# A change to a kernel

A Trainium2 kernel in raw Bass. Each change is traced through the code before it is run; then its result is given, and at the end why.

## The inputs

From the reference program:

~~~python
D_MODEL = 2048
BATCH = 1
SEQ = 256
DEPTH = 1
HEAD_DIM = 64
N_FOX_HEADS = 16
N_DIL_HEADS = 16
FOX_WIDTH = N_FOX_HEADS * HEAD_DIM
DIL_WIDTH = N_DIL_HEADS * HEAD_DIM
MIX_WIDTH = FOX_WIDTH + DIL_WIDTH
ROPE_THETA = 500000.0
ROPE_DIM = HEAD_DIM // 4
DILATED_PAIRS = ((128, 1), (512, 4), (2048, 16))
Q_BLOCK = 128
PEER_HEADS = 8
PEER_N_KEYS = 128
PEER_N_EXPERTS = PEER_N_KEYS * PEER_N_KEYS
PEER_KEY_DIM = 256
PEER_HALF = PEER_KEY_DIM // 2
PEER_TOPK = 16
PEER_TOKEN_BLOCK = 128
RMS_EPS = 1e-6
IN_COLS = 3 * FOX_WIDTH + N_FOX_HEADS + 3 * DIL_WIDTH
MIX_WIDTH_2 = D_MODEL
SWA_WIDTH = 3 * MIX_WIDTH_2 // 8
SWA_HEADS = SWA_WIDTH // HEAD_DIM
SWA_KV_HEADS = SWA_HEADS // 3
SWA_GROUP = SWA_HEADS // SWA_KV_HEADS
WINDOW = 128
SWA_BLOCK = 128
REL_BUCKETS = 32
REL_MAX_DIST = 128
GLA_WIDTH = 3 * MIX_WIDTH_2 // 8
GLA_HEADS = 4
GLA_DV = GLA_WIDTH // GLA_HEADS
GLA_DK = GLA_DV // 2
GLA_LOWRANK = 16
GLA_CHUNK = 64
GATE_NORMALIZER = 16.0
GATE_LOG_MIN = -1.0
def setup_inputs(seed=0):
    out = dict(first_inputs(seed))
    for name, value in second_inputs(seed + 1).items():
        if name != "x":
            out[name + "_2"] = value
    return out
def setup_inputs(seed=0):
    import zlib
    import numpy as np
    out = dict(_drawn_inputs(seed))
    spreads = {}
    factors = {'fox_out_gain': 4.153,
     'dil_out_gain': 3.711,
     'ffn_norm_gain': 22.267,
     'swa_sinks_2': 8.0,
     'gla_gate_b_2': 3.729,
     'gla_norm_2': 10.525,
     'sb_out_norm_2': 8.475,
     'swa_out_norm_2': 4.149,
     'norm_mlp_2': 2.997}
    for name, (base, spread) in spreads.items():
        noise = np.random.default_rng([zlib.crc32(name.encode()), seed]).standard_normal(out[name].shape)
        drawn = base * np.exp(spread * noise) if base else spread * noise
        out[name] = __import__('jax').numpy.asarray(drawn.astype(out[name].dtype))
    for name, factor in factors.items():
        out[name] = (out[name] * factor).astype(out[name].dtype)
    return out
~~~

## The kernel

This version passes the check below. Parts that the changes do not touch are left out, as marked.

~~~python
from contextlib import ExitStack
import numpy as np
import concourse.bass as bass
from concourse import mybir
ALU = mybir.AluOpType
ACT = mybir.ActivationFunctionType
F32 = mybir.dt.float32
F32R = mybir.dt.float32r
BF16 = mybir.dt.bfloat16
U32 = mybir.dt.uint32
AX = mybir.AxisListType.X
P = 128
S = 256
NT = S // P
D = 2048
KT = D // P
HD = 64
EPS = 1e-6
NEG = -1e30
SUB = 8
RING = 4
WIDE = 512
IN1 = 6160
# ... lines 24 to 30 stand in the diff
PH, TOPK, NKEY = 8, 16, 128
HALF_J = 64
N1, NB1 = 440, 14
N2, NB2 = 428, 12
PEER_ROUNDS, MLP_ROUNDS = 8, 4
C_IDENT, C_IOTA = 0, 128
K_UTRI, K_ONES, K_SUF, K_GTRI, K_GBLK, K_COS, K_SIN, K_HALF, K_MASK, K_COUNT, K_STRICT = (
# ... lines 38 to 83 left out
def build(nc, a, out):
    ctx = ExitStack()
    with ctx:
        def sb(name, shape, dt=F32, stack=ctx):
            return stack.enter_context(nc.sbuf_tensor(name, shape, dt))
        def sem(name):
            return ctx.enter_context(nc.semaphore(name))
# ... lines 91 to 96 left out
        back = sb("back", [P, NT, WIDE])
        stats = sb("stats", [P, 4, 16])
        big = sb("big", [P, 18464])
        proj1 = big[:, 0:NT * IN1].rearrange("p (t n) -> p t n", t=NT)
# ... lines 101 to 106 stand in the diff
        skT = big[:, 8192:10240].rearrange("p (g n) -> p g n", g=16)
        sc = big[:, 10240:14336].rearrange("p (t g n) -> p t g n", t=NT, g=16)
        cand = big[:, 14336:16384]
        top_v = big[:, 0:512].rearrange("p (t g k) -> p t g k", t=NT, g=16)
        top_i = big[:, 512:1024].rearrange("p (t g k) -> p t g k", t=NT, g=16)
        top_f = big[:, 1024:1536].rearrange("p (t g k) -> p t g k", t=NT, g=16)
        best_v = big[:, 1536:1792].rearrange("p (t g k) -> p t g k", t=NT, g=PH)
# ... lines 114 to 137 left out
        with ExitStack() as part:
# ... lines 139 to 144 left out
            c_rest = sb("c_rest", [16, S], F32, part)
            c_mid = sb("c_mid", [16, S], BF16, part)
# ... lines 147 to 156 stand in the diff
            mask_b = sb("mask_b", [P, 3 * P], BF16, part)
            fbias = sb("fbias", [P, 16], F32, part)
# ... lines 159 to 162 left out
            gw = sb("gw", [33, 384], F32, part)
            blT = sb("blT", [33, S], F32, part)
            k_end = sb("k_end", [P, NT, 2, 384], F32, part)
            with ExitStack() as fox:
# ... lines 167 to 176 stand in the diff
            sbz = sb("sbz", [P, 4, 3 * P], F32, part)
            sbt = sb("sbt", [P, 4, 3 * P], F32, part)
            sbb = sb("sbb", [P, 4, 3 * P], F32, part)
            sb1 = sb("sb1", [P, 4, 3 * P], F32, part)
        ps = ctx.enter_context(nc.psum_tensor("ps", [P, 8, 512], F32))
        ps_flat = ps[:].rearrange("p b n -> p (b n)")
        rel_rows = nc.dram_tensor("rel_rows", (SWA_H, P, TW + 1), F32, kind="Internal").ap()
        hid_rows = nc.dram_tensor("hid_rows", (4 * PEER_ROUNDS, P, NT * WIDE), F32, kind="Internal").ap()
        ident = fix[:, C_IDENT:C_IDENT + P]
        iota = fix[:, C_IOTA:C_IOTA + P]
        def KC(at, n=P):
            return kc[:, at:at + n]
        raw_loaded = [sem(f"raw_loaded{i}") for i in range(RING)]
        hi_made, lo_made, chunk_used = sem("hi_made"), sem("lo_made"), sem("chunk_used")
        copied_out, added_out = sem("copied_out"), sem("added_out")
        hid_turned, hid_full = sem("hid_turned"), sem("hid_full")
        hid_hi, hid_lo = sem("hid_hi"), sem("hid_lo")
        spilled, reloaded = sem("spilled"), sem("reloaded")
        fix_loaded, kc_loaded, x_loaded = sem("fix_loaded"), sem("kc_loaded"), sem("x_loaded")
        gain_loaded, small_loaded, stats_set = sem("gain_loaded"), sem("small_loaded"), sem("stats_set")
        rows_stored, bias_loaded = sem("rows_stored"), sem("bias_loaded")
        squared, var_made, rooted, normed = sem("squared"), sem("var_made"), sem("rooted"), sem("normed")
        x_turned, x_hi_made, x_lo_made = sem("x_turned"), sem("x_hi_made"), sem("x_lo_made")
        qk_turned, qk_copied, scored = sem("qk_turned"), sem("qk_copied"), sem("scored")
        max_made, exp_made, counted = sem("max_made"), sem("exp_made"), sem("counted")
        p_turned, p_copied, pv_made, head_out = sem("p_turned"), sem("p_copied"), sem("pv_made"), sem("head_out")
        gate_abs, gate_soft, gate_log = sem("gate_abs"), sem("gate_soft"), sem("gate_log")
        cum_made, cum_copied, roped = sem("cum_made"), sem("cum_copied"), sem("roped")
        pick_made, c_split = sem("pick_made"), sem("c_split")
        act_step, dve_step, pool_step = sem("act_step"), sem("dve_step"), sem("pool_step")
        masks_made, rel_ready, rel_made, row_copied = sem("masks_made"), sem("rel_ready"), sem("rel_made"), sem("row_copied")
        pq_turned, pq_copied, sc_made, sc_copied = sem("pq_turned"), sem("pq_copied"), sem("sc_made"), sem("sc_copied")
        gate_diff, gate_exp, chosen_made = sem("gate_diff"), sem("gate_exp"), sem("chosen_made")
        ch_turned, ch_copied = sem("ch_turned"), sem("ch_copied")
        one1_made, is2_made, one2_made, g_summed, g_copied = sem("one1_made"), sem("is2_made"), sem("one2_made"), sem("g_summed"), sem("g_copied")
        bl_turned, bl_copied, gpre_made = sem("bl_turned"), sem("bl_copied"), sem("gpre_made")
        gla_abs, gla_soft, gla_log = sem("gla_abs"), sem("gla_soft"), sem("gla_log")
        gla_sum, gla_exp, gla_ops = sem("gla_sum"), sem("gla_exp"), sem("gla_ops")
        gla_dec, gla_decexp = sem("gla_dec"), sem("gla_decexp")
        gt_made, gt_copied, gs_made, gs_masked = sem("gt_made"), sem("gt_copied"), sem("gs_made"), sem("gs_masked")
# ... lines 217 to 222 stand in the diff
        blocks = acts = adds = 0
        for name, nb, kind in (("in1", NB1, "act"), ("out1", 4, "add"), ("query", 4, "act"),
                               ("peer", 8 * PEER_ROUNDS, "both"),
                               ("in2", NB2, "act"), ("out2", 4, "add"), ("mlp", 8 * MLP_ROUNDS, "both")):
            sections[name] = (blocks, acts, adds, nb)
            blocks += nb
            acts += {"act": nb, "add": 0, "both": nb // 2}[kind]
            adds += {"act": 0, "add": nb, "both": nb // 2}[kind]
        all_blocks, all_acts, all_adds = blocks, acts, adds
        def after(name):
            b, x, y, nb = sections[name]
            kind = {"in1": (1, 0), "query": (1, 0), "in2": (1, 0), "out1": (0, 1), "out2": (0, 1)}.get(name, (.5, .5))
# ... lines 235 to 250 stand in the diff
        def static(v):
            return isinstance(v, int)
        whole = [(0, D)]
        mix1_segs = [(0, 1024), (1024, 1024)]
        mix2_segs = [(0, 768)] + [(768 + GLA_V * i, GLA_V) for i in range(GLA_H)] + [(1536, 512)]
        norms = [(h, mix, whole), (mix, mix, mix1_segs), (h, mix, whole), (h, h, whole),
                 (h, mix, whole), (mix, mix, mix2_segs), (h, mix, whole), (h, h, whole)]
        block = ctx.enter_context(nc.Block())
        @block.sync
        def _(sp):
# ... lines 261 to 266 left out
            def gemm(name, w):
                b0, _, _, nb = sections[name]
                def blk(b, parity):
                    for c in range(SUB):
                        load(b0 + b, c, w[b, c])
                over_blocks(sp, nb, blk)
# ... lines 273 to 309 left out
        def _(pool):
            steps = [0]
            def step(ins):
                steps[0] += 1
                ins.then_inc(pool_step, 1)
                pool.wait_ge(pool_step, steps[0])
# ... lines 316 to 335 left out
            for half in range(2):
                base = 32 * half
                def batch(n, slot, half=half, base=base):
                    pool.wait_ge(is2_made, base + n + 1)
                    at = bass.ds(8 * n, 8)
# ... lines 341 to 391 left out
        def _(act):
            steps = [0]
            def step(ins):
                steps[0] += 1
                ins.then_inc(act_step, 1)
                act.wait_ge(act_step, steps[0])
            def norm(k):
# ... lines 399 to 407 left out
                if k == 5:
                    act.wait_ge(head_out, FOX_H + DIL_H + SWA_H + SB_H)
                    act.wait_ge(go_copied, GLA_H * NT)
# ... lines 411 to 418 left out
            def turn_hi(k):
                for g in range(8):
                    act.wait_ge(x_turned, 8 * k + g + 1)
                    act.activation(x_hi[:, 2 * g:2 * g + 2, :].rearrange("p k s -> p (k s)"), ps[:, 4 + g % 2, :],
                                   ACT.Copy).then_inc(x_hi_made, 1)
            def drain(B, parity, n, dst):
                act.wait_ge(chunk_used, SUB * (B + 1))
# ... lines 426 to 432 stand in the diff
                def blk(b, parity):
                    for c in range(SUB):
# ... lines 435 to 441 stand in the diff
                b0 = sections[name][0]
                def one(r):
                    for i in range(8):
                        B = b0 + 8 * r + i
                        for c in range(SUB):
                            if c == 3 and 1 <= i <= 4:
                                act.wait_ge(chunk_used, SUB * B)
# ... lines 449 to 453 left out
                                last.then_inc(copied_out, 1)
# ... lines 455 to 474 left out
            def exp_head(i, sink=None):
# ... lines 476 to 479 left out
                src, scale = (ps[:, 4 + i % 2], HD ** -0.5) if sink is None else (biased[:, i % 2], 1.0)
                act.activation(prob[:, i % 2, 0:P], src[:, 0:P], ACT.Exp, bias=s[:, 1, 0:1],
                               scale=scale, accum_out=s[:, 2, 0:1])
                last = act.activation(prob[:, i % 2, P:3 * P], src[:, P:3 * P], ACT.Exp, bias=s[:, 1, 1:2],
                                      scale=scale, accum_out=s[:, 2, 1:2])
# ... lines 485 to 518 left out
            b0, c0, _, _ = sections["peer"]
# ... lines 520 to 569 left out
            def beside(base, half):
                def extra(pos):
                    pos += base
                    if half == 0 and pos == 12:
                        reload(0)
                    if half == 0 and pos == 56:
                        act.wait_ge(gate_diff, 1)
                        act.activation(big[:, 1536:1792], big[:, 1536:1792], ACT.Exp).then_inc(gate_exp, 1)
                    if half == 0 and pos == 71:
                        act.wait_ge(ch_turned, 3)
                        for s in range(3):
                            act.activation(chosenT[:, s, :], ps[:, 4 + s // 2, S * (s % 2):S * (s % 2) + S], ACT.Copy).then_inc(ch_copied, 1)
                    for n in batches_at(half, pos - 4):
                        copy_gates(half, n)
# ... lines 584 to 594 left out
            with act.Fori(0, 2) as r:
# ... lines 596 to 598 left out
            act.wait_ge(rel_made, 1)
            act.activation(relrow[:], ps[0:SWA_H, 0, 0:TW + 1], ACT.Copy).then_inc(row_copied, 1)
# ... lines 601 to 636 stand in the diff
                    copy_qk(first + n)
                if 1 <= n <= SB_H:
                    i = n - 1
                    act.wait_ge(sb_abs, i + 1)
                    step(act.activation(sbt[:, i % 4], sbt[:, i % 4], ACT.Exp, scale=-1.0))
                    act.activation(sbt[:, i % 4], sbt[:, i % 4], ACT.Ln, bias=1.0).then_inc(sb_soft, 1)
                if 3 <= n <= SB_H + 2:
                    i = n - 3
# ... lines 645 to 652 stand in the diff
            turn_hi(5)
            rounds("mlp", 4 * PEER_ROUNDS, MLP_ROUNDS, ACT.Relu)
            norm(7)
        @block.vector
        def _(dve):
            V = nc.vector
            steps = [0]
            def step(ins):
                steps[0] += 1
                ins.then_inc(dve_step, 1)
                dve.wait_ge(dve_step, steps[0])
            gains_due = [16, 48, 64, 80, 96, 192, 208, 224]
            def norm(k):
                src, dst, segs = norms[k]
                dve.wait_ge(squared, k + 1)
                if len(segs) == 1:
                    V.tensor_scalar(stats[:, 1, :], stats[:, 0, :], 1.0 / D, EPS, ALU.mult, ALU.add).then_inc(var_made, 1)
                elif len(segs) == 2:
                    V.tensor_scalar(stats[:, 1, :], stats[:, 0, :], 1.0 / 1024, EPS, ALU.mult, ALU.add).then_inc(var_made, 1)
                else:
# ... lines 673 to 675 left out
                    V.tensor_scalar(var[:, :, 1:5], ssq[:, :, 1:5], 1.0 / GLA_V, EPS, ALU.mult, ALU.add).then_inc(var_made, 1)
# ... lines 677 to 686 left out
            def turn_lo(k):
                for g in range(8):
                    dve.wait_ge(x_hi_made, 8 * k + g + 1)
                    V.tensor_tensor(x_lo[:, 2 * g:2 * g + 2, :].rearrange("p k s -> p (k s)"), ps[:, 4 + g % 2, :],
                                    x_hi[:, 2 * g:2 * g + 2, :].rearrange("p k s -> p (k s)").bitcast(F32),
                                    ALU.subtract).then_inc(x_lo_made, 1)
            def add_block(B, parity, at):
                dve.wait_ge(chunk_used, SUB * (B + 1))
                for t in range(NT):
# ... lines 696 to 709 stand in the diff
                b0 = sections[name][0]
                def rest(r, i):
                    dve.wait_ge(hid_hi, h0 + 4 * r + i + 1)
                    pair = ps[:, 4 + 2 * (i % 2):6 + 2 * (i % 2), :].rearrange("p b n -> p (b n)")
                    V.tensor_tensor(a_lo[:, 4 * i:4 * i + 4, :].rearrange("p k s -> p (k s)"), pair,
                                    a_hi[:, 4 * i:4 * i + 4, :].rearrange("p k s -> p (k s)").bitcast(F32),
                                    ALU.subtract).then_inc(hid_lo, 1)
# ... lines 717 to 739 left out
            def max_swa(i):
# ... lines 741 to 743 left out
                s, src, dst = hs[:, i % 4], ps[:, 4 + i % 2], biased[:, i % 2]
# ... lines 745 to 883 left out
            def batch(half, n):
# ... lines 885 to 898 left out
                at = slice(8 * n, 8 * n + 8)
# ... lines 900 to 943 left out
            def beside(base, half):
                def extra(pos):
                    pos += base
                    if half == 0:
                        search(pos)
                    for n in batches_at(half, pos):
                        batch(half, n)
                    if half == 0 and pos == 124 or half == 1 and pos == 60:
                        dve.wait_ge(g_copied, 32 * half + 32)
# ... lines 953 to 963 left out
            with dve.Fori(0, 2) as r:
                phase(True, 8, r + 5, True, True, 1)
            phase(True, 8, 7, True, False, 1)
            add_block(b0 + 63, 1, 3)
# ... lines 968 to 974 stand in the diff
            dve.wait_ge(small_loaded, 16 * 7)
            dve.wait_ge(bias_loaded, 16)
            i0, i1 = FOX_H + DIL_H, FOX_H + DIL_H + SWA_H
            for n in range(i0 + 1, i1 + 3):
                if n <= i1:
                    max_swa(n - 1)
                if i0 + 2 <= n <= i1 + 1:
# ... lines 982 to 1029 stand in the diff
                    g = i1 + i
                    dve.wait_ge(scored, g + 1)
                    if i >= 4:
                        dve.wait_ge(pv_made, g - 3)
                    V.tensor_scalar(sbz[:, i % 4], ps[:, 4 + g % 2, 0:3 * P], HD ** -0.5, None, ALU.mult)
                    step(V.tensor_scalar(sbt[:, i % 4], ps[:, 4 + g % 2, 0:3 * P], -(HD ** -0.5), None, ALU.mult))
                    V.tensor_tensor(sbt[:, i % 4], sbt[:, i % 4], sbz[:, i % 4], ALU.max).then_inc(sb_abs, 1)
                if 3 <= n <= SB_H + 2:
                    i = n - 3
                    dve.wait_ge(sb_sum, i + 1)
                    V.tensor_tensor(sbb[:, i % 4], ps[:, i % 2, 0:3 * P], sbb[:, i % 4], ALU.add).then_inc(sb_add, 1)
                if 2 <= n <= SB_H + 1:
# ... lines 1042 to 1047 left out
                    V.tensor_tensor(sb1[:, i % 4, 2 * P:3 * P], sb1[:, i % 4, 2 * P:3 * P], KC(K_STRICT),
                                    ALU.mult).then_inc(sb_log, 1)
                if 4 <= n <= SB_H + 3:
# ... lines 1051 to 1053 left out
                    V.tensor_tensor(sbw[:, i % 4, 2 * P:3 * P], sbw[:, i % 4, 2 * P:3 * P], KC(K_STRICT),
                                    ALU.mult).then_inc(sb_w, 1)
                if n >= 6:
                    i = n - 6
                    g = i1 + i
                    dve.wait_ge(pv_made, g + 1)
                    for t in range(NT):
                        last = V.tensor_copy(mix[:, t, 1536 + HD * i:1536 + HD * i + HD], ps[:, 2 + g % 2, HD * t:HD * t + HD])
# ... lines 1062 to 1073 stand in the diff
            turn_lo(5)
            rounds("mlp", 4 * PEER_ROUNDS, MLP_ROUNDS)
            norm(7)
        @block.tensor
        def _(pe):
            mm = pe.matmul
            def turn(k, due):
                due()
                for g in range(8):
                    if g >= 2 or k > 0:
                        pe.wait_ge(x_lo_made, 8 * k + g - 1)
                    for kk in range(2):
                        for t in range(NT):
                            at = 2 * g + kk
# ... lines 1088 to 1090 left out
            def chunk(B, parity, c, n, hi, lo):
                pe.wait_ge(lo_made, SUB * B + c + 1)
                for kk in range(2):
# ... lines 1094 to 1096 left out
                    for t in range(NT):
                        o = ps[:, bank(parity, t), 0:n]
                        xh, xl = hi[:, k, t * P:t * P + P], lo[:, k, t * P:t * P + P]
                        mm(o, xh, wh, start=(k == 0), stop=False)
# ... lines 1101 to 1107 stand in the diff
                def blk(b, parity):
                    if not static(b) or b >= 2:
# ... lines 1110 to 1116 stand in the diff
                    pe.wait_ge(copied_out, acts + 4 * r + i + 1)
                    free = h0 + 4 * r + i - 1
                    if not static(free) or free > 0:
# ... lines 1120 to 1125 left out
                def one(r, first):
                    for i in range(8):
                        if i < 2 and first:
                            pe.wait_ge(copied_out, acts)
                            pe.wait_ge(added_out, adds)
                        elif 2 <= i < 6:
                            pe.wait_ge(copied_out, acts + 4 * r + i - 1)
                        else:
                            pe.wait_ge(added_out, adds + 4 * r + (i - 5 if i >= 6 else i - 1))
# ... lines 1135 to 1197 left out
            for n in range(heads + 3):
# ... lines 1199 to 1210 left out
                if n >= 3:
                    i = n - 3
                    at = FV + HD * i if i < FOX_H else DV + HD * (i - FOX_H)
# ... lines 1214 to 1219 left out
            for g in range(8):
                if g >= 2:
                    pe.wait_ge(pq_copied, g - 1)
                for kk in range(2):
                    for t in range(NT):
                        at = 2 * g + kk
# ... lines 1226 to 1238 left out
            b0, c0, d0, _ = sections["peer"]
# ... lines 1240 to 1282 left out
            def beside(base, half):
                def extra(pos):
                    pos += base
                    if half == 0 and pos == 67:
                        turn_chosen()
                    for n in batches_at(half, pos + 1):
                        batch(half, n)
                    if half == 0 and pos == 122 or half == 1 and pos == 58:
                        pe.wait_ge(g_copied, 32 * half + 32)
# ... lines 1292 to 1302 left out
            with pe.Fori(0, 2) as r:
                phase(True, 8, r + 5, True, True)
            phase(True, 8, 7, True, False)
            pe.wait_ge(rel_ready, 1)
# ... lines 1307 to 1314 stand in the diff
                if n < i1:
                    m = n - i0
                    turn_qk(n, proj2, AQ + HD * m, AK + HD * (m // SWA_G))
# ... lines 1318 to 1321 left out
                if n >= i0 + 3:
                    i = n - 3
# ... lines 1324 to 1373 stand in the diff
                    turn_qk(g, proj2, CQ + HD * n, CK + HD * n)
                if 1 <= n <= SB_H:
# ... lines 1376 to 1382 left out
                    mm(o[:, S:3 * P], k[:, P:S], q[:, P:S], start=True, stop=True).then_inc(scored, 1)
# ... lines 1384 to 1393 left out
                if 5 <= n <= SB_H + 4:
                    i = n - 5
                    at = CV + HD * i
                    pv(i1 + i, sb_w, i + 1, sbw[:, i % 4], proj2[:, 0, at:at + HD], proj2[:, 1, at:at + HD])
            turn(4, lambda: pe.wait_ge(mixed2, NT))
# ... lines 1399 to 1402 left out
def blocks_of(w, n):
    k, m = w.shape
    return w.reshape(k // 256, 2, P, m // n, n).transpose(3, 0, 2, 1, 4)
def kernel(**inputs):
    import concourse.bacc as _bacc
    from concourse.bass_utils import run_bass_kernel_spmd as _run
    w = {k: np.asarray(v) for k, v in inputs.items()}
    arrays = {
        "w_in": blocks_of(w["w_in"][0], N1),
        "w_out": blocks_of(w["w_out"][0], WIDE),
# ... lines 1413 to 1419 stand in the diff
        "peer_sub_keys": w["peer_sub_keys"][0].reshape(16, NKEY, P).transpose(2, 0, 1),
        "fix": fixed_constants(), "kc": attention_constants(), "buck": bucket_constants(),
# ... lines 1422 to 1434 left out
~~~

## The check

Each version is built for the chip and then run in the instruction-level simulator with its race detector on. The run must end, and the outputs must be finite and agree with the reference within bounds. A version can fail by a data race, a semaphore race, a deadlock, NaN or inf, wrong values, a read of memory that it has not written, or a refusal by the build. The simulator fills memory that was never written with NaN and refuses most reads of bytes that still belong to an earlier tile.

## Change 1, to the kernel above

~~~diff
--- before.py
+++ after.py
@@ -24,7 +24,7 @@
 FQ, FK, FV, FG, DQ, DK, DV = 0, 1024, 2048, 3072, 3088, 4112, 5136
 FOX_H = DIL_H = 16
 IN2 = 5136
-AQ, AK, AV, BQ, BK, BV, BR, BL, CQ, CK, CV = 0, 768, 1024, 1280, 1664, 2048, 2816, 3584, 3600, 4112, 4624
+BQ, BK, BV, BL, AQ, AK, AV, BR, CQ, CK, CV = 0, 384, 768, 1536, 1552, 2320, 2576, 2832, 3600, 4112, 4624
 SWA_H, SWA_G = 12, 3
 GLA_H, GLA_K, GLA_V, GLA_R = 4, 96, 192, 16
 SB_H = 8
@@ -101,6 +101,15 @@
         proj2 = big[:, 0:NT * IN2].rearrange("p (t n) -> p t n", t=NT)
         mix = big[:, 12320:16416].rearrange("p (t n) -> p t n", t=NT)
         gain = big[:, 16416:18464]
+        g_log = big[:, 10272:11040].rearrange("p (t n) -> p t n", t=NT)
+        q_dec = big[:, 11040:11808].rearrange("p (t n) -> p t n", t=NT)
+        qdT = big[0:GLA_K, 11808:12320].rearrange("p (a s) -> p a s", a=4)
+        state = mix[0:GLA_K, 0, 0:4 * GLA_V].rearrange("p (a n) -> p a n", a=4)
+        g_tmp = mix[:, :, 1536:1536 + 384]
+        back_flat = back[:].rearrange("p t n -> p (t n)")
+        k_inv = back_flat[:, 0:768].rearrange("p (t n) -> p t n", t=NT)
+        g_sc = back_flat[:, 768:896]
+        g_dec = back_flat[0:GLA_K, 896:896 + 4 * GLA_H]
         last_gain = big[:, 0:D]
         pq = big[:, 0:4096].rearrange("p (t n) -> p t n", t=NT)
         pqT = big[:, 4096:8192].rearrange("p (g s) -> p g s", g=16)
@@ -147,10 +156,6 @@
             c_parts = sb("c_parts", [80, 2, S], BF16, part)
             rope = sb("rope", [P, 4, 32, 8], F32, part)
             biased = sb("biased", [P, 2, 3 * P], F32, part)
-            g_log = sb("g_log", [P, NT, 384], F32, part)
-            g_tmp = sb("g_tmp", [P, 384], F32, part)
-            q_dec = sb("q_dec", [P, NT, 384], F32, part)
-            k_inv = sb("k_inv", [P, NT, 384], F32, part)
         with ExitStack() as part:
             sb("beside_x", [P, 2 * KT * S], F32, part)
             kc = sb("kc", [P, K_COLS], F32, part)
@@ -167,10 +172,6 @@
                 pick = sb("pick", [80, FOX_H, S], BF16, fox)
             with ExitStack() as swa:
                 bias_t = sb("bias_t", [P, SWA_H, S], F32, swa)
-            g_dec = sb("g_dec", [GLA_K, 4], F32, part)
-            qdT = sb("qdT", [GLA_K, 4, P], F32, part)
-            state = sb("state", [GLA_K, 4, GLA_V], F32, part)
-            g_sc = sb("g_sc", [P, P], F32, part)
             sbw = sb("sbw", [P, 4, 3 * P], F32, part)
         with ExitStack() as part:
             sb("beside_qk", [P, 1024], F32, part)
@@ -217,6 +218,7 @@
         gd_made, state_made, go_made, go_copied = sem("gd_made"), sem("state_made"), sem("go_made"), sem("go_copied")
         sb_abs, sb_soft, sb_log, sb_sum = sem("sb_abs"), sem("sb_soft"), sem("sb_log"), sem("sb_sum")
         sb_add, sb_exp, sb_w = sem("sb_add"), sem("sb_exp"), sem("sb_w")
+        qdT_cleared = sem("qdT_cleared")
         br_exp, mixed2 = sem("br_exp"), sem("mixed2")
         out_stored = sem("out_stored")
         sections = {}
@@ -235,16 +237,20 @@
             return b + nb, x + int(nb * kind[0]), y + int(nb * kind[1])
         def bank(parity, t):
             return 2 * parity + t
-        def over_blocks(eng, nb, block):
-            block(0, 0)
-            block(1, 1)
-            if nb == 4:
-                block(2, 0)
-                block(3, 1)
-            else:
-                with eng.Fori(0, nb // 2 - 1) as i:
-                    block(2 * i + 2, 0)
-                    block(2 * i + 3, 1)
+        def over_blocks(eng, nb, block, first=2, last=0):
+            first = 4 if nb == 4 else first
+            for b in range(first):
+                block(b, b % 2)
+            if nb > first:
+                with eng.Fori(0, (nb - first - last) // 2) as i:
+                    block(2 * i + first, 0)
+                    block(2 * i + first + 1, 1)
+            for b in range(nb - last, nb):
+                block(b, b % 2)
+        GLA_STEPS = GLA_H * NT
+        def gla_step(pos, at):
+            n, odd = divmod(pos - at, 2)
+            return n if not odd and 0 <= n < GLA_STEPS else -1
         GATES_AT = {0: 74, 1: 4}
         def batches_at(half, pos):
             return [m for m in range(32) if GATES_AT[half] + 3 * m // 2 == pos]
@@ -426,7 +432,7 @@
                 for t in range(NT):
                     last = act.activation(dst(t), ps[:, bank(parity, t), 0:n], ACT.Copy)
                 last.then_inc(copied_out, 1)
-            def gemm(name, n, dst):
+            def gemm(name, n, dst, first=2, last=0, extra=None):
                 b0, _, _, nb = sections[name]
                 def place(b):
                     return lambda t: dst[:, t, bass.ds(b * n, n)]
@@ -435,7 +441,9 @@
                         if c == 3 and dst is not None and not (static(b) and b == 0):
                             drain(b0 + b - 1, 1 - parity, n, place(b - 1))
                         split_hi(act, b0 + b, c, n)
-                over_blocks(act, nb, blk)
+                        if extra and static(b) and b >= 4:
+                            extra(SUB * (b - 4) + c)
+                over_blocks(act, nb, blk, first, last)
                 if dst is not None:
                     drain(b0 + nb - 1, 1, n, place(nb - 1))
             def rounds(name, h0, count, func):
@@ -601,36 +609,49 @@
             act.wait_ge(row_copied, 1)
             norm(4)
             turn_hi(3)
-            gemm("in2", N2, proj2)
+            def gla(pos):
+                if pos == 6:
+                    act.wait_ge(bl_turned, 1)
+                    act.wait_ge(pool_step, 3)
+                    act.activation(blT[0:GLA_R, :], ps[0:GLA_R, 4, 0:S], ACT.Copy).then_inc(bl_copied, 1)
+                if pos == 8:
+                    act.wait_ge(gla_abs, 1)
+                    step(act.activation(k_inv, g_log, ACT.Exp, scale=-1.0))
+                    act.activation(q_dec, k_inv, ACT.Ln, bias=1.0).then_inc(gla_soft, 1)
+                if pos == 10:
+                    act.wait_ge(gla_sum, 1)
+                    act.activation(g_tmp, ps[:, 4:6, 0:384], ACT.Copy)
+                    act.activation(q_dec, ps[:, 4:6, 0:384], ACT.Exp)
+                    act.activation(k_inv, ps[:, 4:6, 0:384], ACT.Exp, scale=-1.0).then_inc(gla_exp, 1)
+                if pos == 12:
+                    act.wait_ge(gla_ops, 1)
+                    act.activation(k_end[:, :, 1], k_end[:, :, 0], ACT.Exp).then_inc(gla_exp, 1)
+                if pos == 14:
+                    act.wait_ge(gla_dec, 1)
+                    act.activation(g_dec, ps[0:GLA_K, 4, 0:4 * GLA_H], ACT.Exp).then_inc(gla_decexp, 1)
+                if pos in (49, 53):
+                    t = (pos - 49) // 4
+                    act.wait_ge(copied_out, sections["in2"][1] + 9)
+                    act.activation(proj2[:, t, BQ:BQ + 768], proj2[:, t, BR:BR + 768], ACT.Exp, scale=-1.0).then_inc(br_exp, 1)
+                n = gla_step(pos, 15)
+                if n >= 0:
+                    act.wait_ge(gt_made, n + 1)
+                    if n:
+                        act.wait_ge(go_made, n)
+                    act.activation(qdT[:, 2:4, :].rearrange("p a s -> p (a s)"), ps[0:GLA_K, 4, 0:S], ACT.Copy).then_inc(gt_copied, 1)
+                n = gla_step(pos, 17)
+                if n >= 0:
+                    hh, t = divmod(n, NT)
+                    act.wait_ge(go_made, n + 1)
+                    act.activation(mix[:, t, 768 + GLA_V * hh:768 + GLA_V * (hh + 1)], ps[:, 7, 0:GLA_V],
+                                   ACT.Copy).then_inc(go_copied, 1)
+            gemm("in2", N2, proj2, 8, 2, gla)
             for n in range(FOX_H + DIL_H, FOX_H + DIL_H + SWA_H + 1):
                 if n < FOX_H + DIL_H + SWA_H:
                     copy_qk(n)
                 if n > FOX_H + DIL_H:
                     i = n - 1 - FOX_H - DIL_H
                     exp_head(n - 1, sinks[:, i:i + 1])
-            act.wait_ge(bl_turned, 1)
-            act.wait_ge(pool_step, 3)
-            act.activation(blT[0:GLA_R, :], ps[0:GLA_R, 0, 0:S], ACT.Copy).then_inc(bl_copied, 1)
-            for t in range(NT):
-                act.wait_ge(gla_abs, t + 1)
-                step(act.activation(k_inv[:, t], g_log[:, t], ACT.Exp, scale=-1.0))
-                act.activation(q_dec[:, t], k_inv[:, t], ACT.Ln, bias=1.0).then_inc(gla_soft, 1)
-            for t in range(NT):
-                act.wait_ge(gla_sum, t + 1)
-                act.activation(q_dec[:, t], ps[:, 0, 0:384], ACT.Exp)
-                act.activation(k_inv[:, t], ps[:, 0, 0:384], ACT.Exp, scale=-1.0).then_inc(gla_exp, 1)
-                act.wait_ge(gla_ops, 2 * t + 1)
-                act.activation(k_end[:, t, 1], k_end[:, t, 0], ACT.Exp).then_inc(gla_exp, 1)
-            for hh in range(GLA_H):
-                act.wait_ge(gla_dec, hh + 1)
-                act.activation(g_dec[:], ps[0:GLA_K, 0, 0:4], ACT.Exp).then_inc(gla_decexp, 1)
-                for t in range(NT):
-                    n = NT * hh + t
-                    act.wait_ge(gt_made, n + 1)
-                    act.activation(qdT[:, 2:4, :].rearrange("p a s -> p (a s)"), ps[0:GLA_K, 1, 0:S], ACT.Copy).then_inc(gt_copied, 1)
-                    act.wait_ge(go_made, n + 1)
-                    act.activation(mix[:, t, 768 + GLA_V * hh:768 + GLA_V * (hh + 1)], ps[:, 4, 0:GLA_V],
-                                   ACT.Copy).then_inc(go_copied, 1)
             first = FOX_H + DIL_H + SWA_H
             for n in range(SB_H + 4):
                 if n < SB_H:
@@ -645,8 +666,6 @@
                     act.wait_ge(sb_add, i + 1)
                     act.activation(sbw[:, i % 4], sbb[:, i % 4], ACT.Exp).then_inc(sb_exp, 1)
             norm(5)
-            for t in range(NT):
-                act.activation(proj2[:, t, BQ:BQ + 768], proj2[:, t, BR:BR + 768], ACT.Exp, scale=-1.0).then_inc(br_exp, 1)
             turn_hi(4)
             gemm("out2", WIDE, None)
             norm(6)
@@ -696,14 +715,16 @@
                     last = V.tensor_tensor(h[:, t, at * WIDE:(at + 1) * WIDE], ps[:, bank(parity, t), :],
                                            h[:, t, at * WIDE:(at + 1) * WIDE], ALU.add)
                 last.then_inc(added_out, 1)
-            def gemm(name, n, adds):
+            def gemm(name, n, adds, first=2, last=0, extra=None):
                 b0, _, _, nb = sections[name]
                 def blk(b, parity):
                     for c in range(SUB):
                         if c == 3 and adds and b > 0:
                             add_block(b0 + b - 1, 1 - parity, b - 1)
                         split_lo(dve, b0 + b, c, n)
-                over_blocks(dve, nb, blk)
+                        if extra and static(b) and b >= 4:
+                            extra(SUB * (b - 4) + c)
+                over_blocks(dve, nb, blk, first, last)
                 if adds:
                     add_block(b0 + nb - 1, 1, nb - 1)
             def rounds(name, h0, count):
@@ -968,7 +989,65 @@
             norm(3)
             norm(4)
             turn_lo(3)
-            gemm("in2", N2, False)
+            def gla(pos):
+                if pos == 5:
+                    dve.wait_ge(bl_turned, 1)
+                    dve.wait_ge(kc_loaded, 32)
+                    V.memset(qdT[:, 0:2, :], 0.0).then_inc(qdT_cleared, 1)
+                if pos == 7:
+                    dve.wait_ge(gpre_made, 1)
+                    step(V.tensor_scalar(g_log, ps[:, 5:7, 0:384], -1.0, None, ALU.mult))
+                    V.tensor_tensor(g_log, ps[:, 5:7, 0:384], g_log, ALU.max).then_inc(gla_abs, 1)
+                if pos == 9:
+                    dve.wait_ge(gla_soft, 1)
+                    step(V.scalar_tensor_tensor(out=g_tmp, in0=ps[:, 5:7, 0:384], scalar=0.0, in1=q_dec,
+                                                op0=ALU.min, op1=ALU.subtract))
+                    V.tensor_scalar(g_log, g_tmp, 1.0 / 16.0, -1.0, ALU.mult, ALU.max).then_inc(gla_log, 1)
+                if pos == 11:
+                    dve.wait_ge(gla_exp, 1)
+                    V.tensor_tensor(k_end[:, :, 0], ps[:, 6:8, 0:384], g_tmp, ALU.subtract).then_inc(gla_ops, 1)
+                    V.scalar_tensor_tensor(out=q_dec, in0=q_dec, scalar=GLA_K ** -0.5, in1=proj2[:, :, BQ:BQ + 384],
+                                           op0=ALU.mult, op1=ALU.mult)
+                    V.tensor_tensor(k_inv, k_inv, proj2[:, :, BK:BK + 384], ALU.mult).then_inc(gla_ops, 1)
+                if pos == 13:
+                    dve.wait_ge(gla_exp, 2)
+                    step(V.tensor_tensor(g_tmp, k_end[:, :, 1], proj2[:, :, BK:BK + 384], ALU.mult))
+                    V.tensor_scalar(k_end[:, :, 0], g_tmp, KC(K_HALF, 1), None, ALU.mult)
+                    V.tensor_scalar(k_end[:, :, 1], g_tmp, KC(K_HALF + 1, 1), None, ALU.mult).then_inc(gla_ops, 1)
+                if 50 <= pos < 58:
+                    t, part = divmod(pos - 50, 4)
+                    e, r = proj2[:, t, BQ:BQ + 768], proj2[:, t, BR:BR + 768]
+                    if part == 0:
+                        dve.wait_ge(br_exp, t + 1)
+                        step(V.tensor_scalar(e, e, 1.0, None, ALU.add))
+                    if part == 1:
+                        step(V.reciprocal(e, e))
+                    if part == 2:
+                        step(V.tensor_tensor(e, e, r, ALU.mult))
+                n = gla_step(pos, 15)
+                if n >= 0:
+                    hh, t = divmod(n, NT)
+                    if n == 0:
+                        dve.wait_ge(gla_decexp, 1)
+                        dve.wait_ge(qdT_cleared, 1)
+                    dve.wait_ge(gt_copied, n + 1)
+                    V.tensor_copy(qdT[:, 0, 0:64], qdT[:, 2, 0:64])
+                    V.tensor_copy(qdT[:, 1, 64:128], qdT[:, 2, 64:128])
+                    dve.wait_ge(gd_made, n + 1)
+                    if t == 0:
+                        step(V.tensor_copy(state[:, 1], ps[0:GLA_K, 6, 0:GLA_V]))
+                        V.scalar_tensor_tensor(out=state[:, 2], in0=state[:, 1], scalar=g_dec[:, 4 * hh + 1:4 * hh + 2],
+                                               in1=ps[0:GLA_K, 6, GLA_V:2 * GLA_V], op0=ALU.mult,
+                                               op1=ALU.add).then_inc(state_made, 1)
+                    else:
+                        V.scalar_tensor_tensor(out=state[:, 3], in0=state[:, 2], scalar=g_dec[:, 4 * hh + 2:4 * hh + 3],
+                                               in1=ps[0:GLA_K, 6, 0:GLA_V], op0=ALU.mult,
+                                               op1=ALU.add).then_inc(state_made, 1)
+                n = gla_step(pos, 16)
+                if n >= 0:
+                    dve.wait_ge(gs_made, n + 1)
+                    V.tensor_tensor(g_sc, ps[:, 5, 0:P], KC(K_GTRI), ALU.mult).then_inc(gs_masked, 1)
+            gemm("in2", N2, False, 8, 2, gla)
             dve.wait_ge(copied_out, after("in2")[1])
             dve.wait_ge(kc_loaded, 32)
             V.tensor_copy(mask_b[:], KC(K_MASK, 3 * P)).then_inc(masks_made, 1)
@@ -982,48 +1061,6 @@
                     copy_p(n - 2)
                 if n >= i0 + 3:
                     out_head(n - 3, HD * (n - 3 - i0), True)
-            for t in range(NT):
-                dve.wait_ge(gpre_made, t + 1)
-                step(V.tensor_copy(q_dec[:, t], ps[:, 1 + t, 0:384]))
-                step(V.tensor_scalar(g_log[:, t], q_dec[:, t], -1.0, None, ALU.mult))
-                V.tensor_tensor(g_log[:, t], g_log[:, t], q_dec[:, t], ALU.max).then_inc(gla_abs, 1)
-                dve.wait_ge(gla_soft, t + 1)
-                step(V.scalar_tensor_tensor(out=g_tmp[:], in0=ps[:, 1 + t, 0:384], scalar=0.0, in1=q_dec[:, t],
-                                            op0=ALU.min, op1=ALU.subtract))
-                V.tensor_scalar(g_log[:, t], g_tmp[:], 1.0 / 16.0, -1.0, ALU.mult, ALU.max).then_inc(gla_log, 1)
-            for t in range(NT):
-                dve.wait_ge(gla_exp, 2 * t + 1)
-                step(V.tensor_copy(g_tmp[:], ps[:, 1, 0:384]))
-                V.tensor_tensor(k_end[:, t, 0], g_tmp[:], ps[:, 0, 0:384], ALU.subtract).then_inc(gla_ops, 1)
-                step(V.scalar_tensor_tensor(out=q_dec[:, t], in0=q_dec[:, t], scalar=GLA_K ** -0.5,
-                                            in1=proj2[:, t, BQ:BQ + 384], op0=ALU.mult, op1=ALU.mult))
-                step(V.tensor_tensor(k_inv[:, t], k_inv[:, t], proj2[:, t, BK:BK + 384], ALU.mult))
-                dve.wait_ge(gla_exp, 2 * t + 2)
-                step(V.tensor_tensor(g_tmp[:], k_end[:, t, 1], proj2[:, t, BK:BK + 384], ALU.mult))
-                step(V.tensor_scalar(k_end[:, t, 0], g_tmp[:], KC(K_HALF, 1), None, ALU.mult))
-                V.tensor_scalar(k_end[:, t, 1], g_tmp[:], KC(K_HALF + 1, 1), None, ALU.mult).then_inc(gla_ops, 1)
-            for hh in range(GLA_H):
-                dve.wait_ge(gla_decexp, hh + 1)
-                if hh == 0:
-                    step(V.memset(qdT[:, 0:2, :], 0.0))
-                for t in range(NT):
-                    n = NT * hh + t
-                    dve.wait_ge(gt_copied, n + 1)
-                    V.tensor_copy(qdT[:, 0, 0:64], qdT[:, 2, 0:64])
-                    V.tensor_copy(qdT[:, 1, 64:128], qdT[:, 2, 64:128])
-                    dve.wait_ge(gs_made, n + 1)
-                    V.tensor_tensor(g_sc[:], ps[:, 2, 0:P], KC(K_GTRI), ALU.mult).then_inc(gs_masked, 1)
-                    dve.wait_ge(gd_made, n + 1)
-                    if t == 0:
-                        step(V.tensor_copy(state[:, 1], ps[0:GLA_K, 3, 0:GLA_V]))
-                        V.scalar_tensor_tensor(out=state[:, 2], in0=state[:, 1], scalar=g_dec[:, 1:2],
-                                               in1=ps[0:GLA_K, 3, GLA_V:2 * GLA_V], op0=ALU.mult,
-                                               op1=ALU.add).then_inc(state_made, 1)
-                    else:
-                        V.scalar_tensor_tensor(out=state[:, 3], in0=state[:, 2], scalar=g_dec[:, 2:3],
-                                               in1=ps[0:GLA_K, 3, 0:GLA_V], op0=ALU.mult,
-                                               op1=ALU.add).then_inc(state_made, 1)
-                    dve.wait_ge(go_made, n + 1)
             for n in range(1, SB_H + 6):
                 if n <= SB_H:
                     i = n - 1
@@ -1062,12 +1099,7 @@
                     last.then_inc(head_out, 1)
             norm(5)
             for t in range(NT):
-                dve.wait_ge(br_exp, t + 1)
-                e, r = proj2[:, t, BQ:BQ + 768], proj2[:, t, BR:BR + 768]
-                step(V.tensor_scalar(e, e, 1.0, None, ALU.add))
-                step(V.reciprocal(e, e))
-                step(V.tensor_tensor(e, e, r, ALU.mult))
-                V.tensor_tensor(mix[:, t, 768:1536], mix[:, t, 768:1536], e, ALU.mult).then_inc(mixed2, 1)
+                V.tensor_tensor(mix[:, t, 768:1536], mix[:, t, 768:1536], proj2[:, t, BQ:BQ + 768], ALU.mult).then_inc(mixed2, 1)
             turn_lo(4)
             gemm("out2", WIDE, True)
             norm(6)
@@ -1101,7 +1133,7 @@
                         mm(o, xh, wl, start=False, stop=False)
                         last = mm(o, xl, wh, start=False, stop=(k == KT - 1))
                 last.then_inc(chunk_used, 1)
-            def gemm(name, k, n, kind):
+            def gemm(name, k, n, kind, first=2, last=0, extra=None):
                 b0, acts, adds, nb = sections[name]
                 pe.wait_ge(x_lo_made, 8 * k + 8)
                 sem_, base = (copied_out, acts) if kind == "act" else (added_out, adds)
@@ -1110,7 +1142,9 @@
                         pe.wait_ge(sem_, base + b - 1)
                     for c in range(SUB):
                         chunk(b0 + b, parity, c, n, x_hi, x_lo)
-                over_blocks(pe, nb, blk)
+                        if extra and static(b) and b >= 4:
+                            extra(SUB * (b - 4) + c)
+                over_blocks(pe, nb, blk, first, last)
             def rounds(name, h0, count):
                 b0, acts, adds, _ = sections[name]
                 def turn_hidden(r, i):
@@ -1307,8 +1341,68 @@
             pe.wait_ge(small_loaded, 16 * 7)
             mm(ps[0:SWA_H, 0, 0:TW + 1], rel[:], buck[:], start=True, stop=True).then_inc(rel_made, 1)
             turn(3, lambda: pe.wait_ge(normed, NT * 5))
-            gemm("in2", 3, N2, "act")
+            def gla(pos):
+                if pos == 3:
+                    pe.wait_ge(copied_out, sections["in2"][1] + 4)
+                    for t in range(NT):
+                        last = pe.transpose(ps[0:GLA_R, 4, t * P:t * P + P], proj2[:, t, BL:BL + GLA_R], ident)
+                    last.then_inc(bl_turned, 1)
+                if pos == 4:
+                    pe.wait_ge(bl_copied, 1)
+                    pe.wait_ge(pool_step, 3)
+                    for t in range(NT):
+                        last = mm(ps[:, 5 + t, 0:384], blT[:, t * P:t * P + P], gw[:], start=True, stop=True)
+                    last.then_inc(gpre_made, 1)
+                if pos == 7:
+                    pe.wait_ge(gla_log, 1)
+                    for t in range(NT):
+                        mm(ps[:, 4 + t, 0:384], KC(K_GTRI), g_log[:, t], start=True, stop=True)
+                        last = mm(ps[:, 6 + t, 0:384], KC(K_GBLK), g_log[:, t], start=True, stop=True)
+                    last.then_inc(gla_sum, 1)
+                if pos == 11:
+                    pe.wait_ge(gla_exp, 1)
+                    for hh in range(GLA_H):
+                        for t in range(NT):
+                            at = 4 * hh + 2 * t
+                            last = mm(ps[0:GLA_K, 4, at:at + 2], g_log[:, t, GLA_K * hh:GLA_K * (hh + 1)], KC(K_HALF, 2),
+                                      start=True, stop=True)
+                    last.then_inc(gla_dec, 1)
+                n = gla_step(pos, 14)
+                if n >= 0:
+                    hh, t = divmod(n, NT)
+                    pe.wait_ge(gs_masked, n + 1)
+                    pe.wait_ge(state_made, n + 1)
+                    if n:
+                        pe.wait_ge(go_copied, n)
+                    o = ps[:, 7, 0:GLA_V]
+                    mm(o, g_sc, proj2[:, t, BV + GLA_V * hh:BV + GLA_V * (hh + 1)], start=True, stop=False)
+                    if t:
+                        mm(o, qdT[:, 0, :], state[:, 2], start=False, stop=False)
+                    mm(o, qdT[:, 1, :], state[:, 1 if t == 0 else 3], start=False, stop=True).then_inc(go_made, 1)
+                n = gla_step(pos, 12)
+                if n >= 0:
+                    hh, t = divmod(n, NT)
+                    c0 = GLA_K * hh
+                    if n == 0:
+                        pe.wait_ge(gla_ops, 3)
+                        pe.wait_ge(gla_decexp, 1)
+                    pe.transpose(ps[0:GLA_K, 4, 0:P], q_dec[:, t, c0:c0 + GLA_K], ident)
+                    pe.transpose(ps[0:GLA_K, 4, P:S], k_inv[:, t, c0:c0 + GLA_K], ident).then_inc(gt_made, 1)
+                    if n:
+                        pe.wait_ge(state_made, n)
+                    for c in range(2):
+                        last = mm(ps[0:GLA_K, 6, GLA_V * c:GLA_V * (c + 1)], k_end[:, t, c, c0:c0 + GLA_K],
+                                  proj2[:, t, BV + GLA_V * hh:BV + GLA_V * (hh + 1)], start=True, stop=True)
+                    last.then_inc(gd_made, 1)
+                n = gla_step(pos, 13)
+                if n >= 0:
+                    pe.wait_ge(gt_copied, n + 1)
+                    if n:
+                        pe.wait_ge(gs_masked, n)
+                    mm(ps[:, 5, 0:P], qdT[:, 3, :], qdT[:, 2, :], start=True, stop=True).then_inc(gs_made, 1)
+            gemm("in2", 3, N2, "act", 8, 2, gla)
             pe.wait_ge(copied_out, after("in2")[1])
+            pe.wait_ge(go_copied, GLA_STEPS)
             pe.wait_ge(masks_made, 3)
             i0, i1 = heads, heads + SWA_H
             for n in range(i0, i1 + 3):
@@ -1324,50 +1418,6 @@
                     at = AV + HD * ((i - i0) // SWA_G)
                     pv(i, p_copied, i + 1, probT[:, i % 2], proj2[:, 0, at:at + HD], proj2[:, 1, at:at + HD])
             pe.wait_ge(head_out, i1)
-            for t in range(NT):
-                last = pe.transpose(ps[0:GLA_R, 0, t * P:t * P + P], proj2[:, t, BL:BL + GLA_R], ident)
-            last.then_inc(bl_turned, 1)
-            pe.wait_ge(bl_copied, 1)
-            pe.wait_ge(pool_step, 3)
-            for t in range(NT):
-                mm(ps[:, 1 + t, 0:384], blT[:, t * P:t * P + P], gw[:], start=True, stop=True).then_inc(gpre_made, 1)
-            pe.wait_ge(gla_log, NT)
-            for t in range(NT):
-                if t:
-                    pe.wait_ge(gla_ops, 2 * t)
-                mm(ps[:, 0, 0:384], KC(K_GTRI), g_log[:, t], start=True, stop=True)
-                mm(ps[:, 1, 0:384], KC(K_GBLK), g_log[:, t], start=True, stop=True).then_inc(gla_sum, 1)
-            pe.wait_ge(gla_ops, 2 * NT)
-            for hh in range(GLA_H):
-                c0 = GLA_K * hh
-                if hh:
-                    pe.wait_ge(gla_decexp, hh)
-                for t in range(NT):
-                    last = mm(ps[0:GLA_K, 0, 2 * t:2 * t + 2], g_log[:, t, c0:c0 + GLA_K], KC(K_HALF, 2), start=True, stop=True)
-                last.then_inc(gla_dec, 1)
-                for t in range(NT):
-                    n = NT * hh + t
-                    v = proj2[:, t, BV + GLA_V * hh:BV + GLA_V * (hh + 1)]
-                    pe.transpose(ps[0:GLA_K, 1, 0:P], q_dec[:, t, c0:c0 + GLA_K], ident)
-                    pe.transpose(ps[0:GLA_K, 1, P:S], k_inv[:, t, c0:c0 + GLA_K], ident).then_inc(gt_made, 1)
-                    if n:
-                        pe.wait_ge(state_made, n)
-                    for c in range(2):
-                        last = mm(ps[0:GLA_K, 3, GLA_V * c:GLA_V * (c + 1)], k_end[:, t, c, c0:c0 + GLA_K], v, start=True, stop=True)
-                    last.then_inc(gd_made, 1)
-                    pe.wait_ge(gt_copied, n + 1)
-                    mm(ps[:, 2, 0:P], qdT[:, 3, :], qdT[:, 2, :], start=True, stop=True).then_inc(gs_made, 1)
-                    pe.wait_ge(gs_masked, n + 1)
-                    pe.wait_ge(state_made, n + 1)
-                    if n:
-                        pe.wait_ge(go_copied, n)
-                    o = ps[:, 4, 0:GLA_V]
-                    mm(o, g_sc[:], v, start=True, stop=False)
-                    if t:
-                        mm(o, qdT[:, 0, :], state[:, 2], start=False, stop=False)
-                    last = mm(o, qdT[:, 1, :], state[:, 1 if t == 0 else 3], start=False, stop=True)
-                    last.then_inc(go_made, 1)
-            pe.wait_ge(go_copied, GLA_H * NT)
             for n in range(SB_H + 6):
                 g = i1 + n
                 if n < SB_H:
@@ -1413,7 +1463,8 @@
         "peer_query": blocks_of(w["peer_query"][0], WIDE),
         "peer_down": w["peer_down"][0].reshape(P, 32, 4, SUB, 2, P).transpose(1, 3, 5, 4, 2, 0).reshape(32, SUB, P, 2, WIDE),
         "peer_up": w["peer_up"][0].reshape(P, 8, SUB, 2, 4, WIDE).transpose(1, 4, 2, 0, 3, 5).reshape(32, SUB, P, 2, WIDE),
-        "w_in_2": blocks_of(w["w_in_2"][0], N2),
+        "w_in_2": blocks_of(np.concatenate([w["w_in_2"][0][:, at:end] for at, end in (
+            (1280, 2816), (3584, 3600), (0, 1280), (2816, 3584), (3600, IN2))], axis=1), N2),
         "w_out_2": blocks_of(w["w_out_2"][0], WIDE),
         "w_mlp_in_2": blocks_of(w["w_mlp_in_2"][0], WIDE),
         "w_mlp_out_2": w["w_mlp_out_2"][0].reshape(4, SUB, 2, P, 4, WIDE).transpose(0, 4, 1, 3, 2, 5).reshape(16, SUB, P, 2, WIDE),
~~~

### Trace

1. Hunks in order.
- Column constants: B group first (BQ 0, BK 384, BV 768, BL 1536), then AQ 1552, AK 2320, AV 2576, BR 2832, C unchanged.
- `big` views: `g_log` 10272:11040, `q_dec` 11040:11808, `qdT` 11808:12320; `state` and `g_tmp` in `mix`; `k_inv`, `g_sc`, `g_dec` in `back`.
- Separate SBUF tensors of those names removed.
- New semaphore `qdT_cleared`; `over_blocks` gains `first`, `last`; `gla_step` added.
- ACT, DVE and PE `gemm` gain `extra`; GLA bodies move into `gla(pos)` inside the "in2" gemm, on PSUM banks 4 to 7.
- The gate exp and reciprocal move from after `norm(5)` into `gla`.
- PE waits `go_copied >= GLA_STEPS` before SWA. Host weights are permuted.

2. Host permutation. Old order: AQ 0:768, AK 768:1024, AV 1024:1280, BQ 1280, BK 1664, BV 2048:2816, BR 2816:3584, BL 3584:3600, CQ 3600. New concatenation: 1280:2816 lands at 0:1536, 3584:3600 at 1536:1552, 0:1280 at 1552:2832, 2816:3584 at 2832:3600, then the rest. AQ 1552, AK 1552+768=2320, AV 2576, BR 2832: all match.

3. Space. `proj2` ends at 2*5136 = 10272. The views then take 768+768+512 = 2048, ending at 12320, where `mix` starts. `back_flat` has 1024 columns: k_inv 768, g_sc 128, g_dec 16 at 896:912. `state` needs 4*192=768 columns of mix row t=0, and its base 0 is the SWA output range 0:768. `g_tmp` is mix columns 1536:1920, the stick-breaking output range 1536:2048. GLA outputs go to 768:1536. No pair of live GLA buffers overlaps.

4. Block loop. nb=12, first=8, last=2: blocks 0..7 static, Fori (12-8-2)/2 = 1 trip covering blocks 8, 9, then 10, 11 static. For out2 and out1, nb=4 makes first=4. For in1, nb=14, first=2, last=0: 6 trips as before. Parity b%2 agrees. `extra` runs for static b>=4, among them blocks 4..7 with pos 0..31, b=10 with pos 48..55 and b=11 with pos 56..63.
The GLA steps: `gla_step(pos, 17)` reaches n=7 at pos 31, the last static position before the loop. Start 16: n=7 at 30; 15: 29; 14: 28. All eight steps fit.

5. Column availability. Block b yields columns 428b to 428(b+1). PE at pos 3 (block 4, chunk 3) waits `copied_out >= base+4`, so blocks 0..3 are drained: 1712 columns, covering BL end 1552. ACT drains block 3 at b=4, c=3 before `extra(3)`. PE finishes block 3 before it. PE block 4 waits copied base+3, fine. PE at pos 3 then stalls until ACT drains block 3, which needs chunk_used 8*4 of block 3: done. No cycle.
BR 2832:3600 needs blocks 6,7,8 (2568 to 3852), hence 9 blocks drained. ACT at pos 49 waits `copied_out >= base+9`; at block 10, c=1 ACT has itself drained block 8 at b=9, c=3. Satisfied.

6. The gate overwrites `BQ:BQ+768`, columns 0..767 (q and k). Readers of BQ, BK are DVE at pos 11 and 13. Does ACT at pos 49 follow them? ACT earlier waited go_made, which PE issued after gla_ops>=3. Ordered. ACT reads BR, its own drain writes, with a copied_out wait. DVE pos 50 waits br_exp 1, pos 54 waits br_exp 2, and steps on each op. The final product at mixed2 follows `step(...)` of pos 52 and 56. Only mix's readiness depends on norm(5), whose end is left out but was followed by the same mix access before.

7. Ring progress across engines. ACT extras run after `split_hi` of the same chunk, DVE after `split_lo`, PE after `chunk`. PE chunk at position p needs lo_made for p, thus ACT and DVE splits at p. If ACT waits at position p for a PE signal at position p' , PE needs splits through p'. So each ACT/DVE wait at p must be on PE positions <= p.
- PE pos 3: bl_turned; ACT pos 6, DVE pos 5. PE pos 4 waits bl_copied, which ACT makes at pos 6. ACT must reach split 6 while PE has used through chunk 4. The raw ring is RING=4 and hi/lo slot reuse depends on chunk_used in omitted code: the split of chunk 6 can require only chunk_used of an earlier chunk. With four slots, chunk 6 needs chunk 2 used, and PE is at 4. A two-slot ring would need chunk 4 used, which PE has issued too. Does the drain stand in the way? ACT's c==3 drain waits chunk_used of the previous block. Fine.

8. General lead: PE at p waiting on ACT/DVE at p+2 demands used(p) at worst under two slots, still met.
- PE 4 → ACT 6 (lead 2). DVE 7 waits gpre_made (PE 4). ACT 8 waits gla_abs (DVE 7). DVE 9 waits gla_soft (ACT 8). PE 7 waits gla_log (DVE 9), lead 2. DVE 9 needs split_hi 9, made by ACT before extra(9); ACT at 8 needs DVE 7, no cycle. ACT 10 waits gla_sum (PE 7). DVE 11 waits gla_exp 1 (ACT 10). PE 11 waits gla_exp 1: fine. ACT 12 waits gla_ops 1 (DVE 11). DVE 13 waits gla_exp 2 (ACT 12). ACT 14 waits gla_dec (PE 11).
- PE 12 at n=0 waits gla_ops 3 (DVE 13) and gla_decexp (ACT 14), lead 2. Good.
- PE 13: gt_copied 1, ACT pos 15, lead 2. PE 14: gs_masked 1 at DVE pos 16, lead 2; state_made 1 at DVE 15.
- ACT 15 waits gt_made 1 (PE 12). DVE 15 waits gt_copied 1 and gd_made 1 (PE 12). DVE 16 waits gs_made 1 (PE 13). ACT 17 waits go_made 1 (PE 14), and ACT pos 17 n=1 waits gt_made 2 (PE 14, after go mm) and go_made 1. PE 16 go n=1 waits go_copied 1 (ACT 17). All leads are at most 2.

9. Does the raw loader matter? ACT at p+2 needs raw of p+2; slots free by split users, not PE. The split lines are left out, but a lead of two is the smallest a double buffer permits.

10. PSUM hazards. Bank 4: bl transposes; ACT copies; PE pos 7 overwrites bank 4 after gla_log, downstream of bl_copied. Bank 5,6: gpre read by DVE at 7 and 9; PE pos 7 writes 5, 6 after gla_log. Bank 4:6 sum read by ACT at 10 (g_tmp, q_dec, k_inv) and 6:8 by DVE at 11. PE pos 11 writes bank 4 after gla_exp 1, which the last ACT read carries; ACT is FIFO, and increments on completion of the third. Bank 6 mm at pos 12 follows gla_ops 3, after DVE's read. Bank 4 transposes follow gla_decexp. Bank 5 mm at pos 13 follows ACT's reads. Bank 7 follows the DVE read.
Turn_hi/turn_lo used banks 4 and 5; gemm begins with `x_lo_made` >= 8k+8, so they are finished.
Steps: bank 4 next transposes n=1 at PE 14: PE has waited gt_copied 1. Bank 6 n=1 waits state_made 1. state_made increments with the second DVE op, after the step. For t=1 the only reader is that op. Bank 5 waits gs_masked. Bank 7 waits go_copied.

11. SBUF hazards. ACT at pos 10 writes g_tmp: DVE read it in the op that increments gla_log, PE waited that. q_dec was read by the DVE step before. k_inv written at 8, read by Ln: that Ln precedes gla_soft. DVE pos 11: g_tmp is an ACT write, ordered by gla_exp 1; q_dec and k_inv likewise. DVE pos 13 writes g_tmp, read by the pos 11 subtract with gla_ops 1, which ACT 12 awaited: ordered. `k_end[:,:,0]` was read by ACT in the exp before gla_exp 2. `k_end[:,:,1]` is rewritten while g_tmp's op read it, stepped. The q_dec write has no increment of its own; the next op increments gla_ops 2, and DVE is FIFO with in-order completion.
qdT rows 2:4 rewritten by ACT at n waits go_made n, after PE's score mm. DVE copies of qdT[:,2] for n: ACT's overwrite at n+1 waits go_made n+1, which follows state_made n+1, issued after the copies. `qdT[:,0]` writes at n+1 wait gt_copied n+2, after go_made. state[:,1] at t=0 of the next head likewise. g_sc at n: gs_made n+1 is PE in order after... PE at pos 15 (score n=1) follows go n=0 at pos 14; completion is FIFO.

12. `proj2` reads by DVE at 11 and 13 (BQ, BK) and PE's BV: ACT wrote them. DVE waited gla_exp 1, an ACT increment after those drains in ACT's order. PE waited copied_out base+4.

13. Do the aliased regions collide with others? `big` 10272:12320 overlaps peer `sc` and `cand`; `mix` overlaps too. `norm(4)` dst is mix, and turn 3 reads mix: PE transposes done before x_lo_made. Does anything read `mix` or `back` later? `back` is used in the peer stage; peer's last use precedes add_block and norm(3). ACT's pos 8 write to `k_inv` follows gla_abs from DVE. GP or SP might use `back` beyond: the spill is waited earlier by reloads, though those lines are left out. Gain sits at 16416, clear. Norm(4) src h with dst mix: ACT's Square output may go to mix, before turn.
The pos 5 memset of qdT touches big 11808:12064 with only peer remnants before it.

14. SWA heads write mix 0:768 from `out_head`, over `state` (row 0). The last state readers are PE's go mms; DVE's out_head waits pv_made, later in PE order. Fine. SWA uses banks 0..5 possibly, after `go_copied` 8. `biased` lives in the region whose tail shrank. The removed tensors g_log etc. lower the part sizes; k_end sits in the kc part with blT and gw. Were k_end, blT, gw allocated overlapping something live during in2? The parts overlay x_hi/x_lo via `beside_x`: kc, gw, blT, k_end start after x_hi and x_lo's 2*KT*S columns. But the first part also holds a_hi and a_lo, whose overlap with this part is in left-out lines. kc itself must be loaded: `kc_loaded, 32` was waited after in2 earlier, and now at pos 5. Second kc load is issued by Pool in left-out lines; its position relative to in2 is hidden, and Pool is not changed in the diff.

15. If Pool loads kc's second copy without waiting for in2, the pos 5 wait holds; if that load waited for the end of in2, DVE would stay at pos 5, PE would stall at pos 6 and in2 would not end: deadlock. kc overlays the peer stage's buffers presumably, hence the reload. `small_loaded >= 16*7` is waited before norm by PE, so Pool issues such loads ahead of in2, including gw. The author's wait at pos 5 with Pool untouched suggests kc is loaded by then. Likewise Pool's `pool_step, 3` (blT ones row) must precede; Pool has no dependence on in2 copies shown.

16. Legality. `V.tensor_scalar(g_log, ps[:, 5:7, 0:384]...)` has one PSUM input; scalar_tensor_tensor in1 q_dec in SBUF; k_end subtract one PSUM and g_tmp. ACT reads two banks in one instruction. `mm` with K_HALF: KC(K_HALF, 2), N=2. g_dec index 4*hh+2*t+c: t=0 chunk 1 is 4hh+1, t=1 chunk 0 is 4hh+2. Matches the old 1 and 2. The old q_dec copy of the gate preactivation is replaced by direct PSUM reads. ACT `accum`-free. Partition starts are 0 everywhere.
qdT view: big[0:96, 512] as 4x128, right. ps[0:GLA_K,4,0:S] is 256, matches 2:4.

17. Race on `g_log`: DVE writes it at pos 7 and again at pos 9; PE mm read at pos 7 and pos 11; later writers none. `back` ready; norm(5) waits head_out and go_copied; `go_copied >= GLA_H*NT` = 8 is retained. DVE's removed go_made wait is covered by step 11. DVE's g_sc read of `g_sc` by PE waits gs_masked. At PE pos 4 gpre banks 5, 6 are last touched by turn_lo, done.

18. Weighing: every printed dependency closes, with leads of exactly two chunks. The riskiest new access is ACT's `exp` over BQ:BQ+768 at pos 49, closed by go_made through gla_ops 3. The residue is the unseen kc load position and the split ring depth. The forecast is a pass.

Verdict before the run: it passes the check (chance of passing: 77 in 100).

### Result

The version passed the check.

## Why change 1 passed

A near version failed with a data race:

~~~text
RaceCondition: Single-core race (core 0)
WRITE(big) without proper synchronization with prior op WRITE(big) that updates gain_loaded to 144, but this WRITE only waited on gain_loaded >= 96. The prior op is SDMA packets on SWDGE queue 0 (qPoolDynamic) engines 0,1,2,3,4,5,6,7,8,9,10,11,12,13,14,15 (#24 on engine 0).
Prior Instruction I-3098 :  PL DMACopy out=[dt.float32@big_set+17376:[[18464, 128], [1, 192]]] in=[dt.float32@in_gla_norm_2_set:[[0, 128], [1, 192]]] queue=qPoolDynamic mode=Copy oob_is_err=True cce_op=AluOpType.bypass single_packet=False ant_dge_precooked=False  update:S[gain_loaded]+=16
[cut]
~~~

From that version to this one (the hunks that bear on the fault; 14 others are left out):

~~~diff
--- before.py
+++ after.py
@@ -105,5 +105,5 @@
         q_dec = big[:, 11040:11808].rearrange("p (t n) -> p t n", t=NT)
         qdT = big[0:GLA_K, 11808:12320].rearrange("p (a s) -> p a s", a=4)
-        state = big[0:GLA_K, 17184:17952].rearrange("p (a n) -> p a n", a=4)
+        state = mix[0:GLA_K, 0, 0:4 * GLA_V].rearrange("p (a n) -> p a n", a=4)
         g_tmp = mix[:, :, 1536:1536 + 384]
         back_flat = back[:].rearrange("p t n -> p (t n)")
~~~

The easiest place to break was the new home of `state`. Its bytes must be idle from the first GLA step until the last.

The near version put it in `big[0:GLA_K, 17184:17952]`, inside `gain = big[:, 16416:18464]`. That area is not idle during "in2". `gains_due` goes from 96 for `norm(4)` to 192 for `norm(5)`, so six loads for the next norm may land while GLA runs. The message names one, I-3098, which writes 192 columns at `big_set+17376` and brings `gain_loaded` to 144, while the later write had waited only for 96. `state[:, 1]` began at 17184 + 192 = 17376, the same column. The later write is cut from the message, so it is likely `V.tensor_copy(state[:, 1], ...)`.

Here the line is `state = mix[0:GLA_K, 0, 0:4 * GLA_V]`, which is `big` 12320:13088, clear of `gain`. The earlier use of those columns is `norm(4)`'s output. Its transposes precede `x_hi_made`, which DVE awaits in `turn_lo(3)`. The later use is the SWA head output. It follows `pv` matmuls that PE issues after its last `go_made` matmul and `pe.wait_ge(go_copied, GLA_STEPS)`. `g_tmp` holds other columns, 1536:1920, and the GLA outputs go to 768:1536.

The rule, that a write must be ordered after an earlier DMA write to the same bytes, comes from the message.

On a chip. No chip run of this version is shown, and a pass in the simulator leaves that open.

The trace in hindsight. Steps 3, 13 and 14 decided it: they place `state` in `mix`, note "Gain sits at 16416, clear", and order it before the SWA heads.

Step 13 is false in one place: `big` 10272:12320 overlaps `sc` (10240:14336) but not `cand`, which starts at 14336. Only `mix` reaches `cand`.

Step 9 is false in saying that a lead of two is "the smallest a double buffer permits". It is the largest: with two slots, chunk p+2 needs chunk p used.

Step 17 is false: "gpre banks 5, 6 are last touched by turn_lo". `turn_lo` reads `ps[:, 4 + g % 2, :]`, banks 4 and 5, so bank 6 is outside it.

Step 18 is false: "leads of exactly two chunks". PE 12 waits for DVE 13, PE 14 for DVE 15 and PE 16 for ACT 17, each a lead of one; step 8's at most two is right. Step 18 also names the gate exp as riskiest, although the near run points to `state`.

Steps 7, 9, 13, 14 and 15 rest partly on left-out lines for the split ring, the spills and the `kc` load. The pass settles these for the simulator's check.

To carry over. When scratch is moved into a view of a shared buffer, check it against loads that another queue issues ahead for a later stage, and compare the semaphore value already awaited with the value that those loads reach.
